# A change to a kernel

A Trainium2 kernel in Tile. Each change is traced through the code before it is run; then its result is given, and at the end why.

## The inputs

From the reference program:

~~~python
D_MODEL = 1024
BATCH = 1
SEQ = 1024
DEPTH = 1
DEC_BATCH = 8
DEC_SEQ = 4
PAST_LEN = 8192
PAGE_SIZE = 128
MIX_WIDTH = D_MODEL
HGRN_WIDTH = MIX_WIDTH // 2
RET_WIDTH = MIX_WIDTH - HGRN_WIDTH
HGRN_HEADS = 4
HGRN_HEAD_DIM = HGRN_WIDTH // HGRN_HEADS
RET_HEADS = 4
RET_HEAD_DIM = RET_WIDTH // RET_HEADS
IN_SIZES = [HGRN_WIDTH] * 4 + [RET_WIDTH] * 4
IN_COLS = sum(IN_SIZES)
D_FF = ((8 * D_MODEL // 3 + 255) // 256) * 256
CHUNK = 64
ROPE_BASE = 10000.0
DEEPNORM_ALPHA = (2.0 * DEPTH) ** 0.25
DEEPNORM_BETA = (8.0 * DEPTH) ** -0.25
EPS = 1e-5
kernel_name = "hymba_hgrn2_retnet_deepnorm_step"
F32 = jnp.float32
_first_inputs = setup_inputs
_narrow_inputs = setup_inputs
~~~

The reference program's inputs, by name, type and shape:

~~~text
x_prompt: float32 [1, 1024, 1024]
x_sample: float32 [8, 4, 1024]
state_hgrn: float32 [1, 8, 4, 128, 128]
state_ret: float32 [1, 8, 4, 128, 128]
w_in: float32 [1, 1024, 4096]
lb_logits: float32 [2, 512]
hgrn_norm_g: float32 [1, 4, 128]
ret_norm_g: float32 [1, 4, 128]
w_out: float32 [1, 1024, 1024]
ln1_g: float32 [1, 1024]
ln1_b: float32 [1, 1024]
w_gate: float32 [1, 1024, 2816]
w_up: float32 [1, 1024, 2816]
w_down: float32 [1, 2816, 1024]
ln2_g: float32 [1, 1024]
ln2_b: float32 [1, 1024]
~~~

## The kernel

This version passes the check below.

~~~python
from collections import deque
from contextlib import ExitStack
import numpy as np
import concourse.bass as bass
import concourse.tile as tile
from concourse import mybir
F32 = mybir.dt.float32
F32R = mybir.dt.float32r
I32 = mybir.dt.int32
U8 = mybir.dt.uint8
AF = mybir.ActivationFunctionType
ALU = mybir.AluOpType
P = 128
D = 1024
KT = D // P
NP = 1024
NS = 8
TS = 4
ND = NS * TS
T = NP + ND
C = 128
NCH = NP // C
H = 4
FF = 2816
NF = FF // P
CW = 352
NC3 = T // CW
PAST = 8192
RR = 1.1
RA = 1.5
RO = 1.4
RF = 1.0
RB = 1.5
CQ = T // 4
CHB = [(i * CQ, CQ) for i in range(4)]
NQ = 4
CBM = CW
RING = 8
W2 = (6, 5)
GO = [4, 5, 6, 7, 0, 1, 2, 3]
SG = (1, 3, 5, 7)
TV = (6, 7)
HK = KT // 2
HP = 500
TP = 2
TA = (2, 5)
LG = (0, 1, 3, 4, 6, 7)
ALPHA = 2.0 ** 0.25
EPS = 1e-5
MAGIC = float(0x5F3759DF)
LEVELS = [1, 2, 4, 8, 16, 32, 64]
SMALL = LEVELS[:5]
B32 = 32
GAM = [1.0 - 2.0 ** (-5 - h) for h in range(H)]
_CI = {}
def _consts():
    parts = ([], [])
    off = [0, 0]
    def put(name, a):
        a = np.asarray(a, np.float64).reshape(P, -1)
        g = 0 if name in ("ident", "mean", "one") else 1
        _CI[name] = (g, off[g], a.shape[1])
        off[g] += a.shape[1]
        parts[g].append(a)
    put("ident", np.eye(P))
    put("eye", np.tile(np.eye(B32), (P // B32, 1)))
    put("mean", np.full((P, P), 1.0 / D))
    j = np.arange(P)[:, None]
    i = np.arange(P)[None, :]
    put("dm", np.stack([(i >= j) * g ** (-(j + 1.0)) for g in GAM], 1))
    put("ku", np.stack([g ** (127.0 - np.arange(P)) for g in GAM], 1))
    c = np.ones((P, 2 * H, 9))
    for h, g in enumerate(GAM):
        c[:, H + h, :8] = (g ** (np.arange(P) + 1.0))[:, None]
    put("oc", c)
    put("oc2", c * c / P)
    t = np.arange(ND)
    put("crs", np.broadcast_to(np.stack([g ** (t % TS + 1.0) for g in GAM])[None], (P, H, ND)))
    js, is_ = t[:, None], t[None, :]
    dms = np.zeros((P, H, ND))
    for h, g in enumerate(GAM):
        dms[:ND, h] = ((js // TS == is_ // TS) & (is_ >= js)) * g ** np.maximum(is_ - js, 0.0)
    put("dms", dms)
    us = np.ones((P, H))
    for h, g in enumerate(GAM):
        us[:ND, h] = g ** (TS - 1.0 - t % TS)
    put("us", us)
    ms = np.zeros((P, NS))
    for p in range(96):
        ms[p, (p % ND) // TS] = 1.0
    put("ms", ms)
    put("one", np.ones((P, 1)))
    cst, csm = [np.concatenate(x, 1).astype(np.float32) for x in parts]
    masks = np.zeros((P, len(SMALL), 16), np.float32)
    for l, m in enumerate(SMALL):
        idx = [x for x in range(B32) if x & m]
        for q, x in enumerate(idx):
            for y in range(P):
                z = y % B32
                if not (z & m) and z // (2 * m) == x // (2 * m):
                    masks[y, l, q] = 1
    pos = np.concatenate([np.arange(NP), PAST + np.arange(ND) % TS]).astype(np.float32)
    half = P // 2
    inv = np.power(10000.0, (-np.arange(half, dtype=np.float32) / np.float32(half)).astype(np.float64)).astype(np.float32)
    ang = (pos[None, :] * inv[:, None]).astype(np.float32).astype(np.float64)
    cs = np.stack([np.concatenate([np.cos(ang)] * 2, 0), np.concatenate([-np.sin(ang), np.sin(ang)], 0)], 1)
    return cst, csm, masks.reshape(P, -1), cs.astype(np.float32)
_CST, _CSM, _MASKS, _CS = _consts()
def body(tc, ctx, a):
    nc = tc.nc
    V, S, G, PE = nc.vector, nc.scalar, nc.gpsimd, nc.tensor
    mul, add, sub = ALU.mult, ALU.add, ALU.subtract
    AX = mybir.AxisListType.X
    const = ctx.enter_context(tc.tile_pool(name="const", bufs=1))
    big = ctx.enter_context(tc.tile_pool(name="big", bufs=1))
    tmp = ctx.enter_context(tc.tile_pool(name="tmp", bufs=1))
    wp = ctx.enter_context(tc.tile_pool(name="wp", bufs=1))
    psb = {}
    def pj():
        return psb["p"].tile([P, 512], F32, tag="pj", name="pj", bufs=psb["pj"])
    def mx():
        return psb["p"].tile([P, 512], F32, tag="mx", name="mx", bufs=8 - psb["pj"])
    X = big.tile([P, 2, KT, T], F32R, name="X")
    cst = const.tile([P, a["cst"].shape[1]], F32, name="cst")
    par = const.tile([P, 2 * H + 4 * KT], F32, name="par")
    lbt = const.tile([P, 2, H], F32, name="lbt")
    dram = ctx.enter_context(tc.tile_pool(name="dram", bufs=1, space=bass.MemoryType.DRAM))
    xc = dram.tile([KT, P, T], F32, name="xc")
    wc = dram.tile([KT, P, D], F32, name="wc")
    csts = [cst]
    def K_(name):
        g, o, n = _CI[name]
        return csts[g][:, o:o + n]
    ident = K_("ident")
    gh = par[:, 0:2 * H]
    l1g, l1b, l2g, l2b = [par[:, 2 * H + i * KT:2 * H + (i + 1) * KT] for i in range(4)]
    side = deque()
    done = set()
    credit = [0.0]
    def step():
        while side:
            try:
                next(side[0][1])
                return True
            except StopIteration:
                done.add(side.popleft()[0])
        return False
    def drain(key):
        while key not in done and any(k == key for k, _ in side):
            step()
    def tick(rate):
        credit[0] += rate
        while credit[0] >= 1.0:
            credit[0] -= 1.0
            if not step():
                credit[0] = 0.0
    def split(hi, lo, src, eng=None):
        S.copy(hi, src)
        (eng or V).tensor_tensor(lo, src, hi.bitcast(F32), op=sub)
    def ring():
        return [wp.tile([P, HK * P], F32R, tag=t, name=t, bufs=RING) for t in ("bh", "bl")]
    def load_raw(src, shape=(P, KT, P)):
        raw = wp.tile(list(shape), F32, tag="wr", name="wr", bufs=3)
        nc.sync.dma_start(raw, src)
        return raw
    def block(src, eng=None, dst=None):
        hi, lo = dst or [t.rearrange("p (k n) -> p k n", n=src.shape[2]) for t in ring()]
        split(hi, lo, src, eng or G)
        return hi, lo
    def load_w(src, shape=(P, KT, P), eng=None, cen=False, keep=None, dst=None):
        raw = load_raw(src, shape)
        if cen:
            flat = raw.rearrange("p k n -> p (k n)")
            mn = tmp.tile([P, 1], F32, tag="mn", name="mn", bufs=2)
            V.tensor_reduce(mn, flat, axis=AX, op=add)
            V.tensor_scalar(mn, mn, -1.0 / D, None, op0=mul)
            V.tensor_scalar(flat, flat, mn, None, op0=add)
        if keep is not None:
            keep.append(raw)
        h = shape[1] // 2
        return [block(raw[:, i * h:i * h + h], eng[i] if isinstance(eng, tuple) else eng, dst and dst[i]) for i in range(2)]
    def newton(dst, var, y, t):
        V.tensor_scalar(y.bitcast(I32), var.bitcast(I32), -0.5, MAGIC, op0=mul, op1=add)
        for it in range(3):
            V.tensor_tensor(t, var, y, op=mul)
            V.scalar_tensor_tensor(t, t, -0.5, y, op0=mul, op1=mul)
            V.scalar_tensor_tensor(dst if it == 2 else y, t, 1.5, y, op0=add, op1=mul)
    def group(out, ls, rs, rate):
        n = len(ls) * 3
        i = 0
        for (lh, ll), (rh, rl) in zip(ls, rs):
            for l, r in ((lh, rh), (lh, rl), (ll, rh)):
                PE.matmul(out, l, r, start=(i == 0), stop=(i == n - 1))
                i += 1
            if i == n // 2:
                tick(rate)
        tick(rate)
    def wk(w):
        return [(hi[:, k], lo[:, k]) for hi, lo in w for k in range(hi.shape[1])]
    def xk(c0, n):
        return [(X[:, 0, k, c0:c0 + n], X[:, 1, k, c0:c0 + n]) for k in range(KT)]
    with ExitStack() as ctxA:
        psb["p"] = ctxA.enter_context(tc.tile_pool(name="psa", bufs=1, space=bass.MemoryType.PSUM))
        psb["pj"] = 3
        pa = ctxA.enter_context(tc.tile_pool(name="pa", bufs=1))
        def slot(tag, bufs, shape=(P, T), dt=F32):
            return pa.tile(list(shape), dt, tag=tag, name=tag, bufs=bufs)
        q0, k0 = slot("q", 2), slot("k", 2)
        cs = [slot("f", 2) for _ in range(2)]
        xr = [slot(f"M{k}", 1) for k in range(KT)]
        w0 = wp.tile([P, KT, P], F32, tag="wr", name="wr", bufs=3)
        w0b = []
        xs = pa.tile([P, KT, ND], F32, name="xs")
        masks = pa.tile([P, len(SMALL), 16], U8, name="masks")
        csts.append(pa.tile([P, a["csm"].shape[1]], F32, name="csm"))
        for i in range(2):
            ks = slice(4 * i, 4 * i + 4)
            nc.sync.dma_start(w0[:, ks], a["w_in"][4 * H][:, ks])
            w0b.append(block(w0[:, ks], V))
            for k in range(4 * i, 4 * i + 4):
                nc.sync.dma_start(xr[k][:, 0:CW], a["xT"][k, :, 0:CW])
                split(X[:, 0, k, 0:CW], X[:, 1, k, 0:CW], xr[k][:, 0:CW])
        pre = {4 * H: w0b, 5 * H: load_w(a["w_in"][5 * H], eng=V)}
        for c in range(1, NC3):
            sl = slice(c * CW, (c + 1) * CW)
            for k in range(KT):
                nc.sync.dma_start(xr[k][:, sl], a["xT"][k, :, sl])
                split(X[:, 0, k, sl], X[:, 1, k, sl], xr[k][:, sl])
                if c == NC3 - 1:
                    G.tensor_copy(xs[:, k], xr[k][:, NP:T])
            cl = slice(0, CW) if c == 1 else slice(CW, T)
            for i in range(2):
                nc.sync.dma_start(cs[i][:, cl], a["cs"][:, i, cl])
        nc.sync.dma_start(cst, a["cst"])
        nc.sync.dma_start(csts[1], a["csm"])
        nc.sync.dma_start(par, a["par"])
        lraw = pa.tile([P, 2, H], F32, name="lraw")
        nc.sync.dma_start(lraw, a["lb"])
        mraw = pa.tile([P, CBM], F32, tag="sg", name="sg", bufs=3)[:, :len(SMALL) * 16]
        nc.sync.dma_start(mraw, a["masks"])
        V.tensor_copy(masks.rearrange("p l n -> p (l n)"), mraw)
        mxl = pa.tile([P, H], F32, name="mxl")
        V.tensor_tensor(mxl, lraw[:, 0], lraw[:, 1], op=ALU.max)
        V.tensor_tensor(lraw, lraw, mxl.unsqueeze(1).to_broadcast([P, 2, H]), op=sub)
        S.activation(lraw, lraw, AF.Exp)
        V.tensor_tensor(mxl, lraw[:, 0], lraw[:, 1], op=add)
        V.reciprocal(mxl, mxl)
        V.tensor_tensor(lbt[:, 0], lraw[:, 0], mxl, op=mul)
        V.tensor_scalar(lbt[:, 1], lbt[:, 0], -1.0, 1.0, op0=mul, op1=add)
        rate = [RR]
        def proj(mt, chunks=[(c * CW, CW) for c in range(NC3)]):
            w = pre.pop(mt) if mt in pre else load_w(a["w_in"][mt])
            for c0, n in chunks:
                out = pj()[:, :n]
                group(out, wk(w), xk(c0, n), rate[0])
                yield slice(c0, c0 + n), out
        def sigt(n=CW):
            return pa.tile([P, CBM], F32, tag="sg", name="sg", bufs=3)[:, :n]
        vt = {}
        def proj_v(g, pair):
            raws = []
            ws = [load_w(a["w_v"][g * 2 + pair, kh], (P, 4, 256), eng=V if g and not pair else None, keep=raws) for kh in range(2)]
            v0, v1 = slot("v", 3, (P, NCH, P)), slot("v", 3, (P, NCH, P))
            vs = pa.tile([ND, 256], F32, tag="vs", name="vs", bufs=1)
            vst = pa.tile([96, 256], F32R, tag="vst", name="vst", bufs=1)
            bank = pj()
            for i in range(2):
                for b in range(4):
                    k = b if i == 0 else 4 + b
                    PE.matmul(bank[ND * b:ND * b + ND, :256], xs[:, k], raws[k // 4][:, k % 4], start=(i == 0), stop=(i == 1))
            S.copy(vs, bank[:ND, :256])
            for b in range(1, 4):
                V.tensor_tensor(vs, vs, bank[ND * b:ND * b + ND, :256], op=add)
            wv = [x for w in ws for x in wk(w)]
            for w in range(NCH):
                if w % 2 == 0:
                    bank = pj()
                out = bank[:, (w % 2) * 256:(w % 2) * 256 + 256]
                group(out, xk(w * C, C), wv, rate[0] * 0.72)
                if w % 2 == 1:
                    b4 = bank.rearrange("p (w h d) -> p w h d", w=2, h=2)
                    for hh, v in enumerate((v0, v1)):
                        S.copy(v[:, w - 1:w + 1], b4[:, :, hh])
            S.copy(vst[0:ND], vs)
            S.copy(vst[2 * ND:3 * ND], vs)
            V.tensor_tensor(vst[ND:2 * ND], vs, vst[0:ND].bitcast(F32), op=sub)
            for hh, v in enumerate((v0, v1)):
                vt[g, 2 * pair + hh] = (v, vs[:, hh * P:(hh + 1) * P], vst[:, hh * P:(hh + 1) * P])
        qf = {}
        def proj_hqf(h):
            q, k, f = slot("q", 2), slot("k", 2), slot("f", 2)
            for sl, out in proj(h):
                sg = sigt()
                S.activation(sg, out, AF.Sigmoid)
                V.tensor_tensor(q[:, sl], out, sg, op=mul)
            for sl, out in proj(H + h):
                sg = sigt()
                S.activation(sg, out, AF.Sigmoid)
                V.tensor_scalar(f[:, sl], sg, lbt[:, 1, h:h + 1], lbt[:, 0, h:h + 1], op0=mul, op1=add)
                sg = sigt()
                S.activation(sg, out, AF.Sigmoid, scale=-1.0)
                V.tensor_scalar(k[:, sl], sg, lbt[:, 1, h:h + 1], None, op0=mul)
            qf[0, h] = (q, k, f)
        def proj_rqk(h):
            q, k = (q0, k0) if h == 0 else (slot("q", 2), slot("k", 2))
            gens = [(proj(4 * H + h), q, 1.0), (proj(5 * H + h), k, P ** -0.5)]
            for gen, dst, sc in gens * NC3 if h == 0 else [x for x in gens for _ in range(NC3)]:
                sl, out = next(gen)
                sw = sigt()
                S.activation(sw[0:64], out[64:128], AF.Copy, scale=sc)
                S.activation(sw[64:128], out[0:64], AF.Copy, scale=sc)
                t1 = pa.tile([P, CW], F32, tag="t1", name="t1", bufs=2)
                V.scalar_tensor_tensor(t1, out, sc, cs[0][:, sl], op0=mul, op1=mul)
                G.tensor_tensor(sw, sw, cs[1][:, sl], op=mul)
                V.tensor_tensor(dst[:, sl], t1, sw, op=add)
            qf[1, h] = (q, k, None)
        M = {}
        def xmean():
            for c in range(NC3):
                sl = slice(c * CW, (c + 1) * CW)
                zs = pa.tile([P, CW], F32, tag="zs", name="zs", bufs=1)
                for k in range(1, KT):
                    G.tensor_tensor(zs, xr[0][:, sl] if k == 1 else zs, xr[k][:, sl], op=add)
                    if k % 2:
                        yield
                for _ in range(3):
                    yield
                mu = mx()[:, :CW]
                PE.matmul(mu, K_("mean"), zs, start=True, stop=True)
                yield
                for k in range(KT):
                    V.tensor_tensor(xr[k][:, sl], xr[k][:, sl], mu, op=sub)
                    nc.sync.dma_start(xc[k, :, sl], xr[k][:, sl])
                    if k % 2:
                        yield
        def wmean(k):
            wrow = load_raw(a["w_or"][k].rearrange("p (k n) -> p k n", n=P)).rearrange("p k n -> p (k n)")
            mn = tmp.tile([P, 1], F32, tag="mn", name="mn", bufs=2)
            V.tensor_reduce(mn, wrow, axis=AX, op=add)
            V.tensor_scalar(mn, mn, -1.0 / D, None, op0=mul)
            S.activation(wrow, wrow, AF.Identity, bias=mn)
            nc.sync.dma_start(wc[k], wrow)
        def msplit(gi, sl):
            split(X[:, 0, gi, sl], X[:, 1, gi, sl], M[gi // H, gi % H][:, sl], G if gi in SG else V)
        def gate(g, h):
            drain((g, h))
            m = M[g, h]
            last = (g, h) == (0, H - 1)
            for sl, out in proj((3 if g == 0 else 7) * H + h, *[CHB] * last):
                sg = sigt(sl.stop - sl.start)
                S.activation(sg, out, AF.Sigmoid)
                V.tensor_tensor(sg, out, sg, op=mul)
                V.tensor_tensor(m[:, sl], m[:, sl], sg, op=mul)
                if last:
                    for gi in GO:
                        msplit(gi, sl)
        hat = []
        qm = []
        def hgrn_scores(q, k, f, ats):
            if not hat:
                hat.append(slot("at", 1, (P, NCH, C)))
                G.memset(hat[0], 0.0)
            at = hat[0]
            ain = slot("ain", 1, (P, NCH, B32))
            eye = K_("eye")
            for l, m in enumerate([0] + LEVELS):
                for hf in range(2):
                    c4 = range(4 * hf, 4 * hf + 4)
                    h4 = slice(4 * hf, 4 * hf + 4)
                    smp = hf == 1 and m < TS
                    a_ps = mx()
                    if m <= 16:
                        w = 16 if m else B32
                        def cols(t, o):
                            r = t[:, o:o + B32]
                            return r.rearrange("p (b t m) -> p b t m", t=2, m=m)[:, :, 1] if m else r
                        def into(p0, o):
                            r = a_ps[p0:p0 + B32, o:o + w]
                            return r.rearrange("p (b m) -> p b m", m=m) if m else r
                        for c in c4:
                            for b in range(4):
                                o = c * C + b * B32
                                PE.matmul(into(B32 * b, (c % 4) * w), k[:, o:o + B32], cols(q, o), start=True, stop=True)
                        if smp:
                            PE.matmul(into(0, 4 * w), k[:, NP:T], cols(q, NP), start=True, stop=True)
                    elif m == 32:
                        for c in c4:
                            for b in (0, 2):
                                o = c * C + b * B32
                                PE.matmul(a_ps[B32 * b:B32 * b + B32, (c % 4) * B32:(c % 4 + 1) * B32],
                                          k[:, o:o + B32], q[:, o + B32:o + 2 * B32], start=True, stop=True)
                    else:
                        for c in c4:
                            o = c * C
                            PE.matmul(a_ps[0:64, (c % 4) * 64:(c % 4 + 1) * 64], k[:, o:o + 64], q[:, o + 64:o + C], start=True, stop=True)
                    c0, c1 = hf * (NP // 2), (T if smp else (hf + 1) * (NP // 2))
                    if m == 0:
                        V.tensor_tensor(q[:, c0:c1], q[:, c0:c1], f[:, c0:c1], op=mul)
                        V.tensor_tensor(ain[:, h4], a_ps[:, 0:4 * B32].rearrange("p (c i) -> p c i", c=4),
                                        eye.unsqueeze(1).to_broadcast([P, 4, B32]), op=mul)
                        if smp:
                            V.tensor_tensor(ats, a_ps[:ND, 4 * B32:5 * B32], eye[:ND], op=mul)
                        yield
                        continue
                    qv, kv, fv = [t[:, c0:c1].rearrange("p (b t m) -> p b t m", t=2, m=m) for t in (q, k, f)]
                    n2 = (c1 - c0) // (2 * m)
                    V.tensor_tensor(qv[:, :, 1], qv[:, :, 1], fv[:, :, 0, 0:1].to_broadcast([P, n2, m]), op=mul)
                    V.tensor_tensor(kv[:, :, 0], kv[:, :, 0], fv[:, :, 1, 0:1].to_broadcast([P, n2, m]), op=mul)
                    V.tensor_tensor(fv[:, :, 0, 0], fv[:, :, 0, 0], fv[:, :, 1, 0], op=mul)
                    if m <= 16:
                        mk = masks[:, l - 1].rearrange("p (b m) -> p b m", m=m)
                        V.copy_predicated(
                            ain[:, h4].rearrange("p c (b t m) -> p c b t m", t=2, m=m)[:, :, :, 1],
                            mk.unsqueeze(1).to_broadcast([P, 4, 16 // m, m]),
                            a_ps[:, 0:64].rearrange("p (c b m) -> p c b m", c=4, m=m))
                        if smp:
                            V.copy_predicated(ats.rearrange("p (b t m) -> p b t m", t=2, m=m)[:, :, 1], mk[:ND],
                                              a_ps[:ND, 64:80].rearrange("p (b m) -> p b m", m=m))
                    elif m == 32:
                        for b in (0, 2):
                            r = slice(B32 * b, B32 * b + B32)
                            S.copy(at[r, h4, B32 * (b + 1):B32 * (b + 2)], a_ps[r, 0:4 * B32].rearrange("p (c i) -> p c i", c=4))
                    else:
                        S.copy(at[0:64, h4, 64:C], a_ps[0:64, 0:256].rearrange("p (c i) -> p c i", c=4))
                    yield
            for b in range(4):
                r = slice(B32 * b, B32 * b + B32)
                (S.copy if b % 2 else V.tensor_copy)(at[r, :, r], ain[r])
            return at
        def ret_scores(h, q, k, ats, qs):
            at = slot("at", 1, (P, NCH, C))
            dm = K_("dm").rearrange("p (h i) -> p h i", h=H)[:, h]
            for b in range(2):
                a_ps = mx()
                for c in range(4):
                    cc = slice((4 * b + c) * C, (4 * b + c + 1) * C)
                    PE.matmul(a_ps[:, c * C:(c + 1) * C], k[:, cc], q[:, cc], start=True, stop=True)
                V.tensor_tensor(at[:, 4 * b:4 * b + 4], a_ps.rearrange("p (c i) -> p c i", c=4),
                                dm.unsqueeze(1).to_broadcast([P, 4, C]), op=mul)
                yield
            s_ps = mx()
            PE.matmul(s_ps[:ND, :ND], k[:, NP:T], q[:, NP:T], start=True, stop=True)
            V.tensor_tensor(ats, s_ps[:ND, :ND], K_("dms").rearrange("p (h i) -> p h i", h=H)[:ND, h], op=mul)
            G.tensor_tensor(qs, q[:, NP:T], K_("crs").rearrange("p (h i) -> p h i", h=H)[:, h], op=mul)
            return at
        def mixer(g, h):
            q, k, f = qf.pop((g, h))
            gi = g * H + h
            ss = slot("ss", 1, (P, NS, P))
            nc.sync.dma_start(ss, a["st"][g][0, :, h].rearrange("s d e -> d s e"))
            ats = pa.tile([ND, ND], F32, tag="ats", name="ats", bufs=1)
            vb = []
            if g == 0:
                at = yield from hgrn_scores(q, k, f, ats)
                qs = q[:, NP:T]
            else:
                qs = pa.tile([P, ND], F32, tag="qs", name="qs", bufs=1)
                at = yield from ret_scores(h, q, k, ats, qs)
            v, vs, vst = vt.pop((g, h))
            for b in range(2):
                vb.append(pa.tile([96, 4, P], F32R, tag="vb", name="vb", bufs=2))
                G.tensor_tensor(vb[b], vst.bitcast(F32).unsqueeze(1).to_broadcast([96, 4, P]),
                                K_("ms")[:96, 4 * b:4 * b + 4].unsqueeze(2).to_broadcast([96, 4, P]), op=mul)
            if not qm:
                qm.append(pa.tile([P, NS // 2, 2, ND], F32, tag="qm", name="qm", bufs=1))
                G.memset(qm[0], 0.0)
            for u in range(2):
                G.tensor_copy(qm[0][:, :, u, TS * u:TS * u + TS], qs.rearrange("p (j u r) -> p j u r", u=2, r=TS)[:, :, u])
            tk = slot("tk", 1, (P, NCH, P))
            for b in range(2):
                t_ps = mx()
                for c in range(4):
                    PE.transpose(t_ps[:, c * C:(c + 1) * C], k[:, (4 * b + c) * C:(4 * b + c + 1) * C], ident)
                S.activation(tk[:, 4 * b:4 * b + 4], t_ps.rearrange("p (c d) -> p c d", c=4), AF.Copy,
                             scale=1.0 if g == 0 else K_("ku")[:, h:h + 1])
                yield
            s_ps = mx()
            PE.transpose(s_ps[:ND, :P], k[:, NP:T], ident)
            ks = pa.tile([ND, P], F32, tag="ks", name="ks", bufs=1)
            kst = pa.tile([96, P], F32R, tag="kst", name="kst", bufs=1)
            S.activation(ks, s_ps[:ND, :P], AF.Copy, scale=1.0 if g == 0 else K_("us")[:ND, h:h + 1])
            S.copy(kst[0:ND], ks)
            S.copy(kst[ND:2 * ND], ks)
            V.tensor_tensor(kst[2 * ND:3 * ND], ks, kst[0:ND].bitcast(F32), op=sub)
            st = slot("S", 1, (P, NCH, P))
            for b in range(2):
                d_ps = mx()
                for c in range(4):
                    PE.matmul(d_ps[:, c * P:(c + 1) * P], tk[:, 4 * b + c], v[:, 4 * b + c], start=True, stop=True)
                for c in range(4):
                    cc = 4 * b + c
                    if cc == 0:
                        V.tensor_copy(st[:, 0], d_ps[:, 0:P])
                    else:
                        dec = f[:, cc * C:cc * C + 1] if g == 0 else float(GAM[h] ** C)
                        V.scalar_tensor_tensor(st[:, cc], st[:, cc - 1], dec, d_ps[:, c * P:(c + 1) * P], op0=mul, op1=add)
                yield
            nc.sync.dma_start(a["so"][g][0, 0, h], st[:, NCH - 1])
            os_ps = mx()
            for u in range(2):
                for j in range(4):
                    PE.matmul(os_ps[ND * j:ND * j + ND, :P], qm[0][:, j, u], ss[:, 2 * j + u], start=(u == 0), stop=False)
            for j in range(4):
                PE.matmul(os_ps[ND * j:ND * j + 2 * TS, :P], ats[:, 2 * TS * j:2 * TS * j + 2 * TS], vs, start=False, stop=True)
            ot = slot("tk", 1, (P, NCH, P))
            ots = pa.tile([P, P], F32, tag="ots", name="ots", bufs=1)
            sq = pa.tile([P, NCH + 1], F32, tag="sq", name="sq", bufs=2)
            S.activation(ots, os_ps[:, :P], AF.Square)
            V.tensor_reduce(sq[:, NCH:NCH + 1], ots, axis=AX, op=add)
            yield
            o_ps = []
            for b in range(2):
                o = mx()
                o_ps.append(o)
                for c in range(4):
                    cc = 4 * b + c
                    PE.matmul(o[:, c * P:(c + 1) * P], at[:, cc], v[:, cc], start=True, stop=(cc == 0))
                    if cc:
                        PE.matmul(o[:, c * P:(c + 1) * P], q[:, cc * C:(cc + 1) * C], st[:, cc - 1], start=False, stop=True)
                S.activation(ot[:, 4 * b:4 * b + 4], o.rearrange("p (c d) -> p c d", c=4), AF.Square)
                V.tensor_reduce(sq[:, 4 * b:4 * b + 4], ot[:, 4 * b:4 * b + 4], axis=AX, op=add)
                yield
            V.tensor_tensor(sq, sq, K_("oc2").rearrange("p (h c) -> p h c", c=9)[:, gi], op=mul)
            V.tensor_scalar(sq, sq, EPS, None, op0=add)
            rs = pa.tile([P, NCH + 1], F32, tag="rs", name="rs", bufs=2)
            ny, nt = [pa.tile([P, NCH + 1], F32, tag=t, name=t, bufs=1) for t in ("ny", "nt")]
            newton(rs, sq, ny, nt)
            if g == 1:
                V.tensor_tensor(rs, rs, K_("oc").rearrange("p (h c) -> p h c", c=9)[:, gi], op=mul)
            for b in range(2):
                V.tensor_tensor(ot[:, 4 * b:4 * b + 4], o_ps[b].rearrange("p (c d) -> p c d", c=4),
                                rs[:, 4 * b:4 * b + 4].unsqueeze(2).to_broadcast([P, 4, P]), op=mul)
            V.tensor_scalar(ots, os_ps[:, :P], rs[:, NCH:NCH + 1], None, op0=mul)
            for b in range(2):
                d_ps = mx()
                PE.matmul(d_ps, kst, vb[b].rearrange("p s e -> p (s e)"), start=True, stop=True)
                if g == 0:
                    for s in range(4):
                        s4 = 4 * b + s
                        V.scalar_tensor_tensor(ss[:, s4], ss[:, s4], f[:, NP + TS * s4:NP + TS * s4 + 1],
                                               d_ps[:, s * P:(s + 1) * P], op0=mul, op1=add)
                else:
                    V.scalar_tensor_tensor(ss[:, 4 * b:4 * b + 4], ss[:, 4 * b:4 * b + 4], float(GAM[h] ** TS),
                                           d_ps.rearrange("p (s e) -> p s e", s=4), op0=mul, op1=add)
                yield
            nc.sync.dma_start(a["sso"][g][0, :, h].rearrange("s d e -> d s e"), ss)
            yield
            m = slot(f"M{gi}", 1)
            M[g, h] = m
            gsc = gh[:, gi:gi + 1]
            for b in range(2):
                t_ps = mx()
                for c in range(4):
                    PE.transpose(t_ps[:, c * C:(c + 1) * C], ot[:, 4 * b + c], ident)
                S.activation(m[:, 4 * b * C:(4 * b + 4) * C], t_ps, AF.Copy, scale=gsc)
                yield
            t_ps = mx()
            PE.transpose(t_ps[:, :P], ots, ident)
            S.activation(m[:, NP:T].rearrange("p (j r) -> p j r", j=4), t_ps[:, :P].rearrange("p (j n) -> p j n", j=4)[:, :, :2 * TS],
                         AF.Copy, scale=gsc)
        def mix(g, h):
            rate[0] = RR if g else RA
            side.append(((g, h), mixer(g, h)))
        side.append(("xc", xmean()))
        proj_rqk(0)
        proj_v(1, 0)
        mix(1, 0)
        proj_rqk(1)
        mix(1, 1)
        proj_rqk(2)
        proj_v(1, 1)
        mix(1, 2)
        proj_rqk(3)
        mix(1, 3)
        proj_hqf(0)
        proj_v(0, 0)
        mix(0, 0)
        proj_hqf(1)
        mix(0, 1)
        gate(1, 0)
        proj_hqf(2)
        proj_v(0, 1)
        mix(0, 2)
        gate(1, 1)
        wmean(0)
        wmean(1)
        proj_hqf(3)
        mix(0, 3)
        wmean(2)
        wmean(3)
        gate(1, 2)
        wmean(4)
        wmean(5)
        gate(1, 3)
        wmean(6)
        wmean(7)
        gate(0, 0)
        gate(0, 1)
        gate(0, 2)
        wo = {}
        def w_out(m):
            wo[m] = load_w(wc[:, :, m * P:(m + 1) * P].rearrange("k p n -> p k n"))
        gate(0, 3)
        for m in range(2):
            w_out(m)
    with ExitStack() as ctxB:
        psb["p"] = ctxB.enter_context(tc.tile_pool(name="psb", bufs=1, space=bass.MemoryType.PSUM, reuse_waits="tile"))
        psb["pj"] = 4
        pb = ctxB.enter_context(tc.tile_pool(name="pb", bufs=1, reuse_waits="tile"))
        Y = pb.tile([P, KT, T], F32, name="Y")
        XB = pb.tile([P, 2, 3, HK, T // 2], F32R, name="XB")
        def tt(tag, n=CQ, bufs=2):
            return pb.tile([P, CQ], F32, tag=tag, name=tag, bufs=bufs)[:, :n]
        def ut():
            return tt("u", bufs=6)
        def qs_(q):
            return slice(q * CQ, (q + 1) * CQ)
        def windows(n):
            return list(range(0, n - P, P)) + [n - P]
        def spread(rs, n):
            rb = mx()[:, :n]
            for j, o in enumerate(windows(n)):
                PE.matmul(rb[:, P * j:min(P * j + P, n)], rs[:, j:j + 1].to_broadcast([P, P]), ident[:, P * j - o:P], start=True, stop=True)
            return rb
        def rstd(parts, n):
            offs = windows(n)
            nw = len(offs)
            vp = mx()
            for j, o in enumerate(offs):
                for i, s2 in enumerate(parts):
                    PE.matmul(vp[:, j:j + 1], s2[:, o:o + P], K_("one"), start=(i == 0), stop=(i == len(parts) - 1))
            var, t = [vp[:, 8 * i:8 * i + nw] for i in (1, 2)]
            y = tmp.tile([P, 4], F32, tag="ny4", name="ny4", bufs=2)[:, :nw]
            rs = tmp.tile([P, 4], F32, tag="rs3", name="rs3", bufs=2)[:, :nw]
            with tc.high_priority(offset=HP):
                V.tensor_scalar(var, vp[:, :nw], 1.0 / D, EPS, op0=mul, op1=add)
                newton(rs, var, y, t)
            return rs
        def norm(q, g, b, final, w1=3, w2=3):
            n, sl = CQ, qs_(q)
            yield
            s2 = tt("s2")
            for m in range(KT):
                q2 = mx()[:, :n] if m else s2
                S.activation(q2, Y[:, m, sl], AF.Square)
                if m:
                    V.tensor_tensor(s2, s2, q2, op=add)
                if m % 2:
                    yield
            for _ in range(w1):
                yield
            rs = rstd([s2], n)
            for _ in range(w2):
                yield
            rb = spread(rs, n)
            for m in range(KT):
                y = Y[:, m, sl]
                V.tensor_tensor(y, y, rb, op=mul)
                if m in TA:
                    V.tensor_scalar(y, y, g[:, m:m + 1], b[:, m:m + 1], op0=mul, op1=add)
                else:
                    S.activation(y, y, AF.Identity, bias=b[:, m:m + 1], scale=g[:, m:m + 1])
                if final:
                    nc.sync.dma_start(a["yT"][m, :, sl], y)
                else:
                    split(X[:, 0, m, sl], X[:, 1, m, sl], y, G if m in LG else V)
                if m % 2 and m < KT - 1:
                    yield
        zm = {}
        def total(q):
            zm[q] = ut()
            for m in range(1, KT):
                G.tensor_tensor(zm[q], Y[:, 0, qs_(q)] if m == 1 else zm[q], Y[:, m, qs_(q)], op=add)
                yield
        def center(q, mc):
            for m in range(KT):
                y = Y[:, m, qs_(q)]
                G.tensor_tensor(y, y, mc, op=sub)
                yield
        def norm_tail(q, parts, g, b):
            sl = qs_(q)
            rb = spread(rstd(parts, CQ), CQ)
            for m in range(KT):
                y = Y[:, m, sl]
                V.tensor_tensor(y, y, rb, op=mul)
                if m not in TV:
                    S.activation(y, y, AF.Identity, bias=b[:, m:m + 1], scale=g[:, m:m + 1])
                else:
                    V.tensor_scalar(y, y, g[:, m:m + 1], b[:, m:m + 1], op0=mul, op1=add)
                nc.sync.dma_start(a["yT"][m, :, sl], y)
        BX = {"B11": (0, 0), "B21": (1, 0), "B22": (1, 1), "T1": (0, 1)}
        def btile(n, pr, k):
            if n in BX:
                i, j = BX[n]
                return [X[:, hl, HK * i + k, qs_(2 * pr + j)] for hl in range(2)]
            return [XB[:, hl, int(n[1]) - 2, k, pr * CQ:(pr + 1) * CQ] for hl in range(2)]
        def tokens(n, pr):
            return [btile(n, pr, k) for k in range(HK)]
        def combine(pr):
            s0, s1 = qs_(2 * pr), qs_(2 * pr + 1)
            yield
            for k in range(HK):
                t3, t2, t4 = [mx()[:, :CQ] for _ in range(3)]
                V.tensor_tensor(t3, Y[:, HK + k, s1], Y[:, k, s1], op=sub)
                V.tensor_tensor(t2, t3, Y[:, k, s0], op=add)
                split(*btile("T3", pr, k), t3)
                yield
                V.tensor_tensor(t4, Y[:, HK + k, s0], t2, op=sub)
                split(*btile("T2", pr, k), t2)
                split(*btile("T4", pr, k), t4)
                yield
        def combine1(pr):
            for k in range(HK):
                t1 = mx()[:, :CQ]
                V.tensor_tensor(t1, Y[:, k, qs_(2 * pr + 1)], Y[:, k, qs_(2 * pr)], op=sub)
                split(*btile("T1", pr, k), t1)
                yield
        def blocks(src, c, eng=None):
            E = eng or G
            w1, w2 = load_raw(src[c]), load_raw(src[c + 1])
            a11, a12, a21, a22 = w1[:, :HK], w1[:, HK:], w2[:, :HK], w2[:, HK:]
            out = {"A11": block(a11, eng)}
            f1 = pb.tile([P, HK, P], F32, tag="s1", name="s1", bufs=1)
            E.tensor_tensor(f1, a21, a22, op=add)
            E.tensor_tensor(a21, a11, a21, op=sub)
            E.tensor_tensor(a11, f1, a11, op=sub)
            out["S2"] = block(a11, eng)
            out["S3"] = block(a21, eng)
            out["S1"] = block(f1, eng)
            out["A12"] = block(a12, eng)
            E.tensor_tensor(a12, a12, a11, op=sub)
            out["A22"] = block(a22, eng)
            out["S4"] = block(a12, eng)
            return out
        def unit(w, prs, fin, rate):
            X_, Y_, Q_, Z_, u = {}, {}, {}, {}, {}
            near = (X_, Y_, Q_, Z_) if len(prs) == 1 else (X_, Y_)
            def product(wn, xn, bank, first):
                for pr in prs:
                    if first:
                        bank[pr] = (pj if any(bank is n for n in near) else mx)()[:, :CQ]
                    hi, lo = w[wn]
                    rs = tokens(xn, pr)
                    n = 0
                    for k in range(HK):
                        for l, r in ((hi, 0), (hi, 1), (lo, 0)):
                            PE.matmul(bank[pr], l[:, k], rs[k][r], start=(first and n == 0), stop=(n == 3 * HK - 1), skip_group_check=not first)
                            n += 1
                    yield pr
                    tick(rate)
            for pr in product("A11", "B11", X_, True):
                u[pr] = ut()
                with tc.high_priority(offset=HP):
                    S.copy(u[pr], X_[pr])
            for pr in product("S2", "T2", Y_, True):
                with tc.high_priority(offset=HP):
                    V.tensor_tensor(u[pr], Y_[pr], u[pr], op=add)
            v = {}
            for pr in product("S3", "T3", Q_, True):
                v[pr] = ut()
                with tc.high_priority(offset=HP):
                    V.tensor_tensor(v[pr], Q_[pr], u[pr], op=add)
            for pr in product("S1", "T1", Z_, True):
                with tc.high_priority(offset=HP):
                    fin(1, 1, pr, Z_[pr], v[pr])
            for pr in product("A12", "B21", X_, False):
                with tc.high_priority(offset=HP):
                    fin(0, 0, pr, X_[pr], None)
            for pr in product("A22", "T4", Q_, False):
                with tc.high_priority(offset=HP):
                    fin(1, 0, pr, Q_[pr], u[pr])
            for pr in product("S4", "B22", Z_, False):
                with tc.high_priority(offset=HP):
                    fin(0, 1, pr, Z_[pr], u[pr])
        def hid(dt):
            return pb.tile([P, CQ], dt, tag="h", name="h", bufs=16)
        def gate_fin(h):
            def fin(i, j, pr, ps, u):
                g = h[i, 2 * pr + j] = hid(F32)
                if u is not None:
                    V.tensor_tensor(g, ps, u, op=add)
                S.activation(g, ps if u is None else g, AF.Silu)
            return fin
        def up_fin(h):
            def fin(i, j, pr, ps, u):
                g, f = h[i, 2 * pr + j], ut()
                if u is None:
                    V.tensor_tensor(f, ps, g, op=mul)
                else:
                    V.tensor_tensor(f, ps, u, op=add)
                    V.tensor_tensor(f, f, g, op=mul)
                h[i, 2 * pr + j] = hi, lo = hid(F32R), hid(F32R)
                split(hi, lo, f)
            return fin
        def gu(i, wg, wu, q, h, rate):
            po = []
            for w in (wg, wu):
                out = pj()[:, :CQ]
                group(out, wk(w), xk(q * CQ, CQ), rate)
                po.append(out)
            sg = ut()
            h[i, q] = hi, lo = hid(F32R), hid(F32R)
            with tc.high_priority(offset=HP):
                S.activation(sg, po[0], AF.Silu)
                V.tensor_tensor(sg, sg, po[1], op=mul)
                split(hi, lo, sg)
        def down(wd, h, qs, first, rate, squares=None, banks=(pj, mx)):
            for j in (1, 0):
                for q in qs:
                    for mm in range(HK):
                        m = HK * j + mm
                        out = banks[mm % len(banks)]()[:, :CQ]
                        n = 0
                        for i in range(2):
                            hi, lo = wd[i][j]
                            for w, x in ((hi, 0), (hi, 1), (lo, 0)):
                                PE.matmul(out, w[:, mm], h[i, q][x], start=(n == 0), stop=(n == 5))
                                n += 1
                        y = Y[:, m, qs_(q)]
                        with tc.high_priority(offset=HP):
                            if first:
                                V.scalar_tensor_tensor(y, y, ALPHA, out, op0=mul, op1=add)
                            else:
                                V.tensor_tensor(y, y, out, op=add)
                            if squares is not None:
                                squares(m, y)
                        tick(rate)
        def xload(q, m):
            nc.sync.dma_start(Y[:, m, qs_(q)], xc[m, :, qs_(q)])
        def oproj(pr):
            qs = (2 * pr, 2 * pr + 1)
            for i, m in enumerate(list(range(KT))[::1 - 2 * pr]):
                if m not in wo:
                    w_out(m)
                    wo.pop(m - 2 if pr == 0 else m + 2, None)
                for q in qs:
                    out = pj()[:, :CQ]
                    group(out, wk(wo[m]), xk(q * CQ, CQ), RO)
                    y = Y[:, m, qs_(q)]
                    V.scalar_tensor_tensor(y, y, ALPHA, out, op0=mul, op1=add)
                    if pr == 0:
                        xload(q + 2, m)
            for q in qs:
                side.append((("n1", q), norm(q, l1g, l1b, False)))
            side.append((("cb", pr), combine(pr)))
        for q in range(2):
            for m in range(KT):
                xload(q, m)
        for pr in range(2):
            oproj(pr)
        def wdown(p, **kw):
            return [load_w(a["w_down"][2 * p + i].rearrange("p (k n) -> p k n", n=P), cen=True, **{k: v[i] for k, v in kw.items()}) for i in range(2)]
        NPAIR = NF // 2
        h = {}
        ws = [[load_w(a[n][t]) for n in ("w_gate", "w_up")] for t in range(2)]
        for q in range(NQ):
            drain(("n1", q))
            for i in range(2):
                gu(i, *ws[i], q, h, RB)
            if q % 2:
                side.append((("c1", q // 2), combine1(q // 2)))
        wd = wdown(0)
        for pr in range(2):
            drain(("c1", pr))
            down(wd, h, (2 * pr, 2 * pr + 1), True, RB / 2, banks=(pj,))
        while step():
            pass
        for p in range(1, NPAIR - 1):
            h = {}
            if p <= NQ:
                side.append(("t", total(p - 1)))
            unit(blocks(a["w_gate"], 2 * p), (0, 1), gate_fin(h), RF)
            unit(blocks(a["w_up"], 2 * p), (0, 1), up_fin(h), RF)
            while step():
                pass
            if p <= NQ:
                mu = mx()[:, :CQ]
                PE.matmul(mu, K_("mean"), zm[p - 1], start=True, stop=True)
                mc = ut()
                S.copy(mc, mu)
                side.append(("c", center(p - 1, mc)))
            down(wdown(p), h, (0, 2, 1, 3), False, RF / 2)
        p = NPAIR - 1
        h = {}
        unit(blocks(a["w_gate"], 2 * p), (0, 1), gate_fin(h), RF)
        w = blocks(a["w_up"], 2 * p)
        unit(w, (0,), up_fin(h), RF)
        wd = wdown(p, eng=((V, G), (V, G)), dst=[[[XB[:, hl, j, :, i * P:(i + 1) * P] for hl in range(2)] for j in range(2)] for i in range(2)])
        for q in range(2):
            down(wd, h, [q], False, RF / 2, banks=(pj,))
            side.append((("n2", q), norm(q, l2g, l2b, True)))
        unit(w, (1,), up_fin(h), RB)
        down(wd, h, [2], False, RB / 2, banks=(pj,))
        side.append((("n2", 2), norm(2, l2g, l2b, True, 1, 1)))
        s2, parts = ut(), []
        def squares(m, y):
            q2 = s2 if m == HK else ut()
            S.activation(q2, y, AF.Square)
            if m != HK and len(seen) < KT - TP:
                V.tensor_tensor(s2, s2, q2, op=add)
            else:
                parts.append(q2)
            seen.append(m)
        seen = []
        down(wd, h, [3], False, RB / 2, squares, banks=(pj,))
        while step():
            pass
        norm_tail(3, parts, l2g, l2b)
_OUT = {
    "yT": (KT, P, T),
    "hp": (1, 1, H, P, P),
    "rp": (1, 1, H, P, P),
    "hs": (1, NS, H, P, P),
    "rs": (1, NS, H, P, P),
}
def _layout(inputs):
    f = lambda n: np.asarray(inputs[n])
    c = np.ascontiguousarray
    x = np.concatenate([f("x_prompt").reshape(NP, D), f("x_sample").reshape(ND, D)], 0)
    w_in = f("w_in")[0]
    w4 = w_in.reshape(KT, P, 8, 512)
    wv = np.stack([w4[:, :, 2], w4[:, :, 6]], 0).reshape(2, 2, 4, P, 2, 256)
    col = lambda n: f(n).reshape(-1, P).T
    ins = {
        "xT": c(x.T).reshape(KT, P, T),
        "w_in": c(w_in.reshape(KT, P, 32, P).transpose(2, 1, 0, 3)),
        "w_v": c(wv.transpose(0, 4, 1, 3, 2, 5)).reshape(4, 2, P, 4, 256),
        "w_out": c(f("w_out")[0].reshape(KT, P, KT, P).transpose(2, 1, 0, 3)),
        "w_or": c(f("w_out")[0].reshape(KT, P, D)),
        "w_gate": c(f("w_gate")[0].reshape(KT, P, NF, P).transpose(2, 1, 0, 3)),
        "w_up": c(f("w_up")[0].reshape(KT, P, NF, P).transpose(2, 1, 0, 3)),
        "w_down": c(f("w_down")[0].reshape(NF, P, D)),
        "lb": c(f("lb_logits").reshape(2, H, P).transpose(2, 0, 1)),
        "par": c(np.concatenate([col("hgrn_norm_g"), col("ret_norm_g"), col("ln1_g"), col("ln1_b"), col("ln2_g"), col("ln2_b")], 1)),
        "sh": c(f("state_hgrn")),
        "sr": c(f("state_ret")),
        "cst": _CST,
        "csm": _CSM,
        "masks": _MASKS,
        "cs": _CS,
    }
    return ins
def _program(ins):
    import concourse.bacc as _bacc
    nc = _bacc.Bacc("TRN2", target_bir_lowering=False, num_devices=1, dynamic_dma_scratch_size=2048)
    a = {n: nc.dram_tensor(f"in_{n}", v.shape, mybir.dt.from_np(v.dtype), kind="ExternalInput").ap() for n, v in ins.items()}
    for n, s in _OUT.items():
        a["o_" + n] = nc.dram_tensor(f"out_{n}", s, F32, kind="ExternalOutput").ap()
    a["st"] = [a["sh"], a["sr"]]
    a["so"] = [a["o_hp"], a["o_rp"]]
    a["sso"] = [a["o_hs"], a["o_rs"]]
    a["yT"] = a["o_yT"]
    with tile.TileContext(nc, schedule_with_timeline_sim=True) as tc, ExitStack() as ctx:
        body(tc, ctx, a)
    return nc
def kernel(**inputs):
    from concourse.bass_utils import run_bass_kernel_spmd as _run
    ins = _layout(inputs)
    nc = _program(ins)
    r = _run(nc, [{f"in_{n}": v for n, v in ins.items()}], core_ids=[0]).results[0]
    y = r["out_yT"].reshape(D, T).T
    yp = np.ascontiguousarray(y[:NP]).reshape(1, NP, D)
    ys = np.ascontiguousarray(y[NP:]).reshape(NS, TS, D)
    return yp, ys, r["out_hp"], r["out_rp"], r["out_hs"], r["out_rs"]
~~~

## The check

Each version is built for the chip and then run in the instruction-level simulator with its race detector on. The run must end, and the outputs must be finite and agree with the reference within bounds. A version can fail by a data race, a semaphore race, a deadlock, NaN or inf, wrong values, a read of memory that it has not written, or a refusal by the build. The simulator fills memory that was never written with NaN and refuses most reads of bytes that still belong to an earlier tile. Tile gives a tile its slot at its first write; tiles of one tag take their slots in the order in which the code first writes them, while other ready work may be reordered; a deadlock over slots is found when the kernel is built. The race detector takes semaphore waits and drains, with what follows from them, as order. Queue order serves between TensorE's matmuls and transposes, except in the row-tile case below; on another engine it does not order a compute instruction's write after an earlier compute instruction's read, whatever the distance. It also counts as data races, when nothing orders them, two engines on one PSUM bank and 32-partition quadrant, reads included; two matmuls from different row tiles of one tiling mode into one bank and quadrant; and two Pool instructions in which different Q7 cores both read or both write the same 16 partitions, the cores being counted from each operand's start partition. A wait on an engine's compute instruction covers its earlier compute instructions. Most reads of SBUF or PSUM bytes last written under another tensor's name are refused, padding included.

## Change 1, to the kernel above

~~~diff
--- before.py
+++ after.py
@@ -207,12 +207,14 @@
             return pa.tile(list(shape), dt, tag=tag, name=tag, bufs=bufs)
         q0, k0 = slot("q", 2), slot("k", 2)
         cs = [slot("f", 2) for _ in range(2)]
-        xr = [slot(f"M{k}", 1) for k in range(KT)]
         w0 = wp.tile([P, KT, P], F32, tag="wr", name="wr", bufs=3)
         w0b = []
         xs = pa.tile([P, KT, ND], F32, name="xs")
         masks = pa.tile([P, len(SMALL), 16], U8, name="masks")
         csts.append(pa.tile([P, a["csm"].shape[1]], F32, name="csm"))
+        zs = pa.tile([P, CW], F32, name="zs")
+        t1s = [pa.tile([P, CW], F32, name=f"t1{i}") for i in range(2)]
+        xr = [slot(f"M{k}", 1) for k in range(KT)]
         for i in range(2):
             ks = slice(4 * i, 4 * i + 4)
             nc.sync.dma_start(w0[:, ks], a["w_in"][4 * H][:, ks])
@@ -309,7 +311,8 @@
                 sw = sigt()
                 S.activation(sw[0:64], out[64:128], AF.Copy, scale=sc)
                 S.activation(sw[64:128], out[0:64], AF.Copy, scale=sc)
-                t1 = pa.tile([P, CW], F32, tag="t1", name="t1", bufs=2)
+                t1 = t1s[0]
+                t1s.reverse()
                 V.scalar_tensor_tensor(t1, out, sc, cs[0][:, sl], op0=mul, op1=mul)
                 G.tensor_tensor(sw, sw, cs[1][:, sl], op=mul)
                 V.tensor_tensor(dst[:, sl], t1, sw, op=add)
@@ -318,7 +321,6 @@
         def xmean():
             for c in range(NC3):
                 sl = slice(c * CW, (c + 1) * CW)
-                zs = pa.tile([P, CW], F32, tag="zs", name="zs", bufs=1)
                 for k in range(1, KT):
                     G.tensor_tensor(zs, xr[0][:, sl] if k == 1 else zs, xr[k][:, sl], op=add)
                     if k % 2:
~~~

### Trace

1. The hunks, in diff order.
 - Setup hunk: removes the `xr = [slot(f"M{k}", 1) ...]` line before `w0` and restates it after `csm`. It adds `zs`, `[P, CW]` F32, and a two-element list `t1s` named `t10` and `t11`. All are in pool `pa`, whose default is `bufs=1`.
 - `proj_rqk` hunk: `t1` is now `t1s[0]`, followed by `t1s.reverse()`, instead of a fresh tile of tag `t1` with `bufs=2`.
 - `xmean` hunk: the per-chunk `zs` tile (tag `zs`, `bufs=1`) is dropped and the closure's `zs` is used.
 No semaphore, PSUM tag or index is written by hand.

2. The move of `xr`. Its first use is `nc.sync.dma_start(xr[k][:, 0:CW], ...)` in the loop `for i in range(2)`, which still follows the definition. The lines passed over (`w0`, `w0b`, `xs`, `masks`, `csm`) do not read `xr`. Tags stay `M0`..`M7`, one slot each of 1056*4 = 4224 bytes. The later holders, `m = slot(f"M{gi}", 1)`, still come second in each tag. What changes is at most the placement of tags within `pa`.

3. Space. Before: `zs` 1*1408 and `t1` 2*1408 = 4224 bytes per partition. After: `zs` 1408, `t10` 1408, `t11` 1408 = 4224. Growth is zero, and 1408 is a multiple of 32.

4. Could `t10` and `t11` share one slot? That would make the second tile wait on the first, which is used again later, and so deadlock. They carry distinct explicit names and no tag. The existing `csts.append(pa.tile(..., name="csm"))` also has no assigned variable, so the name has to serve as identity there. The printed lines give two names, hence two slots; how the builder derives a tag from a comprehension is not printed.

5. Python scoping. `xmean` now only passes `zs` as an argument and never assigns it, so it resolves to the enclosing name. Nothing rebinds it. `proj_rqk` assigns `t1` locally and mutates `t1s` without rebinding it.

6. `t1s` by hand, h=0. The list `gens * NC3` gives 6 trips: q0, k0, q1, k1, q2, k2.
 - Trip 0 writes `t10`, then the list is reversed.
 - Trip 1 writes `t11`.
 - Trip 2 writes `t10` again.
 - Trip 5 writes `t11`. Six reversals leave `t10` first for h=1.
 - The last trip of h=3 is number 23, on `t11`.
 Each trip writes all 352 columns before `V.tensor_tensor(dst[:, sl], t1, sw, op=add)` reads them, so no byte is read unwritten or under another name.

7. Is trip 2's write of `t10` ordered after trip 0's read? Both are VectorE, where queue order does not order a write after an earlier read. The slot release that used to separate them is gone. The same object is now written again, so the tile's access history yields a write-after-read edge from the add of trip 0 to the STT of trip 2, and Tile turns such edges into waits. If the queue keeps source order, another cover exists: the add of trip 1 waits for STT 1, and STT 1 stands behind add 0. If STT 1 is hoisted above add 0, that second cover lapses and the tracked edge has to order it. The accesses are plain full-tile ones outside any `tile_critical`, so they are visible to the tracking.

8. `zs` by hand.
 - Chunk 0: k=1 writes `zs` from `xr[0]` and `xr[1]`; k=2..7 add in place on Pool, each a read-after-write on the same partitions and cores; then `PE.matmul(mu, K_("mean"), zs, ...)` reads it.
 - Chunk 1: k=1 overwrites `zs` without reading it. The earlier reader is TensorE, so the tracked edge makes Pool wait on the matmul.
 - Chunk 2 is the same.
 The old `bufs=1` tag forced exactly this wait, so neither overlap nor values change. Could the edge close a cycle? The matmul of chunk c needs only chunk c's sums, `cst` and an `mx` bank, none of which depends on chunk c+1's sum.

9. `M` reuse. `xmean` subtracts into `xr[k]` and stores to `xc`; `side` starts with `xc`, so it is finished before `mixer(1,0)` requests `M4`. Its last readers still precede the next holder of each tag.

10. Phase B. `pb` uses `reuse_waits="tile"`, so its tiles wait for the individual `pa` tiles whose bytes they cover. The layout may shift `M`, `t1` and `zs` under `Y` or `XB`. The waits follow the real overlap, and `zs` and `t1s` have their last accesses within phase A. `Y` is filled by `xload` for all 8 k of each quarter before `oproj` reads that quarter. `XB` blocks are split or filled whole before `tokens` or `down` reads them. Nothing depends on a particular address.

11. Operands. Engines, dtypes and partition starts are unchanged: Pool still handles SBUF only, and the two STT inputs are PSUM `out` and SBUF `cs[0]`.

12. Weighing. No certain fault appears. The riskiest new access is the VectorE rewrite of `t10` on trip 2 after trip 0's read; Tile's write-after-read tracking on that tile closes it. A small doubt stays on the default tag in the comprehension. The forecast is a pass.

Verdict before the run: it passes the check (chance of passing: 87 in 100).

### Result

The version passed the check. It also gave the right result on a Trainium2 chip.

## Why change 1 passed

A near version deadlocked:

~~~text
DeadlockException: Deadlock detected!
Tile ss_1274 (needed by I-1275, InstDMACopy from kernel.py::452) is waiting for a slot of tag 'ss' (without tag= or offset=, a tile's tag is its name) of pool 'pa' (bufs=1); all of that tag's slots are held by ss_915.
Tile t1_91 (needed by I-286, InstTensorScalarPtr from kernel.py::316) is waiting for a slot of tag 't1' (without tag= or offset=, a tile's tag is its name) of pool 'pa' (bufs=1); all of that tag's slots are held by t1_90.
[cut]
~~~

From that version to this one:

~~~diff
--- before.py
+++ after.py
@@ -214,5 +214,5 @@
         csts.append(pa.tile([P, a["csm"].shape[1]], F32, name="csm"))
         zs = pa.tile([P, CW], F32, name="zs")
-        t1s = [pa.tile([P, CW], F32, name="t1") for _ in range(2)]
+        t1s = [pa.tile([P, CW], F32, name=f"t1{i}") for i in range(2)]
         xr = [slot(f"M{k}", 1) for k in range(KT)]
         for i in range(2):
~~~

The easiest place to break is the slot count of the two alternating tiles. Both are made once in pool `pa` (`bufs=1`) with no `tag=`, and the message states that such a tile's tag is its name. `name=f"t1{i}"` gives tags `t10` and `t11`, one slot each.

In the near version both were named `t1`, so they shared one slot. Trip 0 of `proj_rqk` writes the first tile. Trip 1 needs the slot for the second, but `t1s.reverse()` brings the first back on trip 2, so its release lies behind work that comes after trip 1. The message names this pair: `t1_91` waits and `t1_90` holds the only slot. Its `ss_1274` line names a tag that the differing line does not touch, and is likely a knock-on.

With two slots the rewrites remain. Trip 2 writes `t10` after trip 0's `V.tensor_tensor(dst[:, sl], t1, sw, op=add)` has read it. `zs` is rewritten after `PE.matmul(mu, K_("mean"), zs, ...)`. Both are whole accesses to one live tile, which Tile's access history orders. Every trip fills all 352 columns before the read. Space stays at 4224 bytes.

The trace in hindsight. Step 4 decided it: it asked whether `t10` and `t11` could share a slot, said that this would deadlock, and relied on the two distinct names. It left open how the tag is derived. The near version's message settles that: the name is the tag. The doubt over the comprehension in step 12 goes with it. Step 7's tracked edge was reasoned from Tile's dependency tracking, and the clean pass agrees with it. Recounted: 1408 and 4224 bytes, six trips per head, and trip 23 on `t11` all hold.

To carry over. When per-trip tiles are replaced by a fixed set made once and reused in turn, check that each has its own tag, or that the tag has as many slots as live tiles; without `tag=` or `offset=` the tag is the name, whatever the list or loop that builds them.
